# A change to a kernel

A Trainium2 kernel in Tile. Each change is traced through the code before it is run; then its result is given, and at the end why.

## The reference

~~~python
import jax, jax.numpy as jnp
from jax import lax
import numpy as np
D_MODEL = 1024
BATCH = 1
SEQ = 512
DEPTH = 1
HEAD_DIM = 64
N_Q_HEADS = 8
N_KV_HEADS = 2
Q_PER_KV = N_Q_HEADS // N_KV_HEADS
ATTN_WIDTH = N_Q_HEADS * HEAD_DIM
KV_WIDTH = N_KV_HEADS * HEAD_DIM
WINDOW = 128
ATTN_BLOCK = WINDOW
ROPE_THETA = 10000.0
CONV_WIDTH = D_MODEL - ATTN_WIDTH
CONV_K = 3
IN_PROJ_WIDTH = ATTN_WIDTH + 2 * KV_WIDTH + 3 * CONV_WIDTH
SPLITS = (ATTN_WIDTH, ATTN_WIDTH + KV_WIDTH, ATTN_WIDTH + 2 * KV_WIDTH,
          ATTN_WIDTH + 2 * KV_WIDTH + CONV_WIDTH, ATTN_WIDTH + 2 * KV_WIDTH + 2 * CONV_WIDTH)
PEER_HEADS = 8
PEER_KEYS = 128
PEER_EXPERTS = PEER_KEYS * PEER_KEYS
PEER_TOPK = 16
PEER_QDIM = 256
PEER_HALF = PEER_QDIM // 2
PEER_CHUNK = 128
N_MOD = 6
EPS = 1e-6
NEG = -1e30
kernel_name = "hymba_swa_sink_shortconv_peer_adaln"
def rmsnorm(x, g):
    x32 = x.astype(jnp.float32)
    y = x32 * lax.rsqrt(jnp.mean(x32 * x32, axis=-1, keepdims=True) + EPS)
    return (y * g.astype(jnp.float32)).astype(x.dtype)
def modulate(h, shift, scale):
    return h * (1.0 + scale[:, None, :]) + shift[:, None, :]
def rope(t, cos, sin):
    t1, t2 = jnp.split(t.astype(jnp.float32), 2, axis=-1)
    out = jnp.concatenate([t1 * cos - t2 * sin, t2 * cos + t1 * sin], axis=-1)
    return out.astype(t.dtype)
def sliding_window_attention(q, k, v, sinks):
    B, S = q.shape[0], q.shape[1]
    nb = S // ATTN_BLOCK
    qb = q.reshape(B, nb, ATTN_BLOCK, N_KV_HEADS, Q_PER_KV, HEAD_DIM)
    def band(t):
        tb = t.reshape(B, nb, ATTN_BLOCK, N_KV_HEADS, HEAD_DIM)
        prev = jnp.pad(tb, ((0, 0), (1, 0), (0, 0), (0, 0), (0, 0)))[:, :-1]
        return jnp.concatenate([prev, tb], axis=2)
    kb, vb = band(k), band(v)
    s = jnp.einsum('bnqhgd,bnkhd->bnhgqk', qb, kb).astype(jnp.float32) * (HEAD_DIM ** -0.5)
    qi = jnp.arange(ATTN_BLOCK)[:, None]
    kj = jnp.arange(2 * ATTN_BLOCK)[None, :]
    dist = qi + ATTN_BLOCK - kj
    blk = jnp.arange(nb)[:, None, None]
    valid = (dist >= 0) & (dist < WINDOW) & (blk * ATTN_BLOCK - ATTN_BLOCK + kj >= 0)
    s = jnp.where(valid[None, :, None, None], s, NEG)
    sink = sinks.astype(jnp.float32).reshape(1, 1, N_KV_HEADS, Q_PER_KV, 1, 1)
    m = jnp.maximum(jnp.max(s, axis=-1, keepdims=True), sink)
    e = jnp.exp(s - m)
    p = e / (jnp.sum(e, axis=-1, keepdims=True) + jnp.exp(sink - m))
    o = jnp.einsum('bnhgqk,bnkhd->bnqhgd', p.astype(v.dtype), vb)
    return o.reshape(B, S, ATTN_WIDTH)
def short_conv(h, w):
    S = h.shape[1]
    hp = jnp.pad(h, ((0, 0), (CONV_K - 1, 0), (0, 0)))
    y = w[0] * hp[:, 0:S]
    for k in range(1, CONV_K):
        y = y + w[k] * hp[:, k:k + S]
    return y
def peer(h, wq, subkeys, u_tab, v_tab):
    B, S, D = h.shape
    T = B * S
    xt = h.reshape(T, D)
    q = (xt @ wq).reshape(T, PEER_HEADS, 2, PEER_HALF)
    sc = jnp.einsum('thpd,hpkd->thpk', q, subkeys).astype(jnp.float32)
    vals, ids = lax.top_k(sc, PEER_TOPK)
    cand = (vals[:, :, 0, :, None] + vals[:, :, 1, None, :]).reshape(T, PEER_HEADS, PEER_TOPK * PEER_TOPK)
    cid = (ids[:, :, 0, :, None] * PEER_KEYS + ids[:, :, 1, None, :]).reshape(T, PEER_HEADS, PEER_TOPK * PEER_TOPK)
    top, pos = lax.top_k(cand, PEER_TOPK)
    idx = jnp.take_along_axis(cid, pos, axis=-1)
    g = jax.nn.softmax(top, axis=-1).astype(h.dtype)
    nc = T // PEER_CHUNK
    def expert_chunk(args):
        xc, ic, gc = args
        u = jnp.take(u_tab, ic, axis=0)
        a = jnp.einsum('chkd,cd->chk', u, xc)
        wgt = gc * jax.nn.gelu(a)
        vv = jnp.take(v_tab, ic, axis=0)
        return jnp.einsum('chk,chkd->cd', wgt, vv)
    out = lax.map(expert_chunk, (xt.reshape(nc, PEER_CHUNK, D),
                                 idx.reshape(nc, PEER_CHUNK, PEER_HEADS, PEER_TOPK),
                                 g.reshape(nc, PEER_CHUNK, PEER_HEADS, PEER_TOPK)))
    return out.reshape(B, S, D)
def setup_inputs(seed: int = 0) -> dict:
    key = jax.random.key(seed)
    ks = jax.random.split(key, 20)
    f32 = jnp.float32
    D = D_MODEL
    def nrm(k, shape, scale):
        return jax.random.normal(k, shape, f32) * scale
    return {
        "x": nrm(ks[0], (BATCH, SEQ, D), 1.0),
        "c": nrm(ks[1], (BATCH, D), 1.0),
        "positions": jnp.broadcast_to(jnp.arange(SEQ, dtype=jnp.int32)[None, :], (BATCH, SEQ)),
        "ada_w": nrm(ks[2], (DEPTH, D, N_MOD * D), 0.5 * D ** -0.5),
        "ada_b": nrm(ks[3], (DEPTH, N_MOD * D), 0.02),
        "norm1_g": 1.0 + nrm(ks[4], (DEPTH, D), 0.02),
        "w_in": nrm(ks[5], (DEPTH, D, IN_PROJ_WIDTH), D ** -0.5),
        "q_norm_g": 1.0 + nrm(ks[6], (DEPTH, HEAD_DIM), 0.02),
        "k_norm_g": 1.0 + nrm(ks[7], (DEPTH, HEAD_DIM), 0.02),
        "sinks": nrm(ks[8], (DEPTH, N_Q_HEADS), 0.5),
        "conv_w": nrm(ks[9], (DEPTH, CONV_K, CONV_WIDTH), CONV_K ** -0.5),
        "attn_out_g": 1.0 + nrm(ks[10], (DEPTH, ATTN_WIDTH), 0.02),
        "conv_out_g": 1.0 + nrm(ks[11], (DEPTH, CONV_WIDTH), 0.02),
        "w_out": nrm(ks[12], (DEPTH, D, D), D ** -0.5),
        "norm2_g": 1.0 + nrm(ks[13], (DEPTH, D), 0.02),
        "peer_wq": nrm(ks[14], (DEPTH, D, PEER_HEADS * PEER_QDIM), D ** -0.5),
        "peer_subkeys": nrm(ks[15], (DEPTH, PEER_HEADS, 2, PEER_KEYS, PEER_HALF), PEER_HALF ** -0.5),
        "peer_u": nrm(ks[16], (DEPTH, PEER_EXPERTS, D), D ** -0.5),
        "peer_v": nrm(ks[17], (DEPTH, PEER_EXPERTS, D), (PEER_HEADS * PEER_TOPK) ** -0.5),
    }
def reference(x, c, positions, ada_w, ada_b, norm1_g, w_in, q_norm_g, k_norm_g, sinks, conv_w,
              attn_out_g, conv_out_g, w_out, norm2_g, peer_wq, peer_subkeys, peer_u, peer_v):
    B, S, _ = x.shape
    inv_freq = ROPE_THETA ** (-jnp.arange(0, HEAD_DIM, 2, dtype=jnp.float32) / HEAD_DIM)
    ang = positions.astype(jnp.float32)[..., None] * inv_freq
    cos = jnp.cos(ang)[:, :, None, :]
    sin = jnp.sin(ang)[:, :, None, :]
    c_act = jax.nn.silu(c)
    for l in range(DEPTH):
        mod = c_act @ ada_w[l] + ada_b[l]
        shift1, scale1, gate1, shift2, scale2, gate2 = jnp.split(mod, N_MOD, axis=-1)
        h = modulate(rmsnorm(x, norm1_g[l]), shift1, scale1)
        proj = h @ w_in[l]
        q, k, v, cb, cc, cu = jnp.split(proj, SPLITS, axis=-1)
        q = rope(rmsnorm(q.reshape(B, S, N_Q_HEADS, HEAD_DIM), q_norm_g[l]), cos, sin)
        k = rope(rmsnorm(k.reshape(B, S, N_KV_HEADS, HEAD_DIM), k_norm_g[l]), cos, sin)
        v = v.reshape(B, S, N_KV_HEADS, HEAD_DIM)
        attn = sliding_window_attention(q, k, v, sinks[l])
        conv = cb * short_conv(cc * cu, conv_w[l])
        merged = jnp.concatenate([rmsnorm(attn, attn_out_g[l]), rmsnorm(conv, conv_out_g[l])], axis=-1)
        x = x + gate1[:, None, :] * (merged @ w_out[l])
        h2 = modulate(rmsnorm(x, norm2_g[l]), shift2, scale2)
        x = x + gate2[:, None, :] * peer(h2, peer_wq[l], peer_subkeys[l], peer_u[l], peer_v[l])
    return x
_drawn_inputs = setup_inputs
def setup_inputs(seed=0):
    import zlib
    import numpy as np
    out = dict(_drawn_inputs(seed))
    spreads = {}
    factors = {'norm1_g': 7.287,
     'q_norm_g': 8.0,
     'k_norm_g': 8.0,
     'sinks': 64.0,
     'attn_out_g': 8.0,
     'conv_out_g': 8.0,
     'norm2_g': 8.0,
     'peer_wq': 4.088,
     'peer_subkeys': 4.095,
     'peer_u': 4.596,
     'peer_v': 4.069}
    for name, (base, spread) in spreads.items():
        noise = np.random.default_rng([zlib.crc32(name.encode()), seed]).standard_normal(out[name].shape)
        drawn = base * np.exp(spread * noise) if base else spread * noise
        out[name] = __import__('jax').numpy.asarray(drawn.astype(out[name].dtype))
    for name, factor in factors.items():
        out[name] = (out[name] * factor).astype(out[name].dtype)
    return out
~~~

## The kernel

This version passes the check below. Parts that the changes do not touch are left out, as marked.

~~~python
import numpy as np
from contextlib import ExitStack
import concourse.bass as bass
import concourse.tile as tile
from concourse import mybir
F32 = mybir.dt.float32
F32R = mybir.dt.float32r
F16 = mybir.dt.float16
BF16 = mybir.dt.bfloat16
I32 = mybir.dt.int32
U32 = mybir.dt.uint32
AF = mybir.ActivationFunctionType
OP = mybir.AluOpType
X = mybir.AxisListType.X
PSUM = bass.MemoryType.PSUM
P = 128
T = 512
NCH = 4
D = 1024
DC = 8
ND = 3
TD = ND * P
# ... lines 23 to 33 stand in the diff
               ("cw", 12), ("sink", 8)):
    SM[_n] = (_o, _o + _w)
    _o += _w
NSM = _o
CS = {}
_o = 0
for _n, _w in (("ident", 128), ("iota", 128), ("invf", 1), ("blk", 128), ("perm", 128), ("mask", 256)):
    CS[_n] = (_o, _o + _w)
    _o += _w
NCS = _o
KEEP = 257
# ... lines 45 to 61 left out
def body(tc, p, dbg=None):
    nc = tc.nc
    es = ExitStack()
    def pool(name, bufs=1, **kw):
        st = ExitStack()
        return st.enter_context(tc.tile_pool(name=name, bufs=bufs, **kw)), st
    cp, cp_s = pool("cp")
    dp, dp_s = pool("dp", space=bass.MemoryType.DRAM)
# ... lines 70 to 78 stand in the diff
            nc.sync.dma_start(p[name], ap)
    def bank(name):
        return psm.tile([P, 512], F32, tag="m", name=name)
    cact = rt.tile([P, D], F32, name="cact", **R4)
    nc.sync.dma_start(cact, p["c"].partition_broadcast(P))
    xT = xp.tile([P, DC, T], F32, name="xT")
    for k in range(0, DC, 2):
        nc.sync.dma_start(xT[:, k:k + 2, :], p["xT"][:, k:k + 2, :])
    sm = cp.tile([P, NSM], F32, name="sm")
    nc.sync.dma_start(sm, p["small"])
    cst = cp.tile([P, KEEP], F32, name="cst")
    nc.sync.dma_start(cst, p["cst"][:, 0:KEEP])
    def S(n, i=None, w=1):
        a, b = SM[n]
        return sm[:, a:b] if i is None else sm[:, a + i:a + i + w]
# ... lines 94 to 96 left out
    ident = C("ident")
    ones = cp.tile([P, P], F32, name="ones")
# ... lines 99 to 101 left out
    iotaX = cp.tile([P, P, 4], F16, name="iotaX")
    nc.vector.tensor_copy(iotaX, C("iota")[:, :, None].to_broadcast([P, P, 4]))
    iotaA = cp.tile([P, 16, 16], F16, name="iotaA")
    nc.vector.tensor_copy(iotaA, C("iota")[:, 0:16, None].to_broadcast([P, 16, 16]))
    mod = cp.tile([P, 48], F32, name="mod")
    s1 = cp.tile([P, 8], F32, name="s1")
    s2 = cp.tile([P, 8], F32, name="s2")
    csig = rt.tile([P, D], F32, name="csig", **R4)
    nc.scalar.activation(csig, cact, AF.Exp, scale=-1.0)
# ... lines 111 to 180 stand in the diff
    ang = tmp("f")
    nc.vector.tensor_copy(ang, pos)
    nc.vector.tensor_scalar_mul(ang, ang, C("invf"))
    nr = tmp("f2")
    MAGIC = 12582912.0
    nc.vector.tensor_scalar_mul(nr, ang, float(1.0 / (2 * np.pi)))
# ... lines 187 to 191 left out
    for cc in (c1, c2, c3):
# ... lines 193 to 197 left out
    nc.vector.tensor_scalar(nr, nr, -1.0, float(np.pi / 2), op0=OP.mult, op1=OP.add)
    nc.scalar.activation(cosT, nr, AF.Sin)
    dump("d_cos", cosT)
    dump("d_sin", sinT)
    qT = a1.tile([P, 4, T], F32, name="qT")
    kT = a1.tile([P, T], F32, name="kT")
    vN = a1.tile([P, NCH, P], F32, name="vN")
# ... lines 205 to 242 stand in the diff
                ps = bank("sc")
                for i in range(2):
                    b = 2 * b2 + i
                    nc.tensor.matmul(ps[:, i * 256 + k0:(i + 1) * 256], qT[gp, b, n * P:(n + 1) * P],
                                     kT[gp, (n - 1) * P + k0:(n + 1) * P], start=True, stop=True)
                h = 4 * g + 2 * b2
                nc.vector.scalar_tensor_tensor(
                    s[:, h:h + 2, k0:], ps.rearrange("p (a k) -> p a k", a=2)[:, :, k0:], 0.125,
                    mask[:, None, k0:].to_broadcast([P, 2, nk]), op0=OP.mult, op1=OP.add)
        m = a1.tile([P, 8], F32, name="m", bufs=2)
        nc.vector.reduce_max(m, s[:, :, k0:], axis=X)
        nc.vector.tensor_max(m, m, S("sink"))
        nm = a1.tile([P, 8], F32, name="nm", bufs=2)
        nc.vector.tensor_scalar_mul(nm, m, -1.0)
        den = a1.tile([P, 8], F32, name="den", bufs=2)
        for h in range(8):
            nc.scalar.activation(s[:, h, k0:], s[:, h, k0:], AF.Exp, bias=nm[:, h:h + 1],
                                 accum_out=den[:, h:h + 1])
        es_ = a1.tile([P, 8], F32, name="es_", bufs=2)
        nc.vector.tensor_add(es_, S("sink"), nm)
# ... lines 263 to 328 stand in the diff
    iT = pp.tile([P, TD], F16, name="iT")
    jT = pp.tile([P, TD], F16, name="jT")
# ... lines 331 to 371 stand in the diff
            nc.vector.max_index(pos[:, c, 0:8], v0, cand[:, c, :])
            nc.vector.match_replace(cand[:, c, :], v0, cand[:, c, :], -3e38)
# ... lines 374 to 380 stand in the diff
        nc.vector.tensor_single_scalar(l2, pos, 3, op=OP.bitwise_and)
        nc.vector.tensor_single_scalar(l12, pos, 12, op=OP.bitwise_and)
        a, b, b1 = it("ra", F16), it("rb", F16), it("rb1", F32)
# ... lines 384 to 396 stand in the diff
        g = R["g"]
        v = R["v"]
        sh = [P, n, 8, 16]
        nc.vector.tensor_sub(g, v, v[:, :, :, 0:1].to_broadcast(sh))
        nc.scalar.activation(g, g, AF.Exp)
        z = rt.tile([P, n, 8], F32, tag=f"z{n}", name="z", bufs=1)
        nc.vector.reduce_sum(z, g, axis=X)
# ... lines 404 to 435 stand in the diff
    dump("d_j", Rd["j"])
    dump("d_g", Rd["g"])
    for c in range(ND):
        pt = bank("ijg")
        for k, x in enumerate("ijg"):
            nc.tensor.transpose(pt[:, k * P:(k + 1) * P], Rd[x][:, c].rearrange("p a b -> p (a b)"), ident)
        cs = slice(c * P, (c + 1) * P)
        nc.scalar.activation(iT[:, cs], pt[:, 0:P], AF.Copy)
# ... lines 444 to 487 stand in the diff
        vs = []
        for hf in range(2):
            vh = vp.tile([P, 512], F32R, tag="vh", name="vh", bufs=3)
            vl = vp.tile([P, 512], F32R, tag="vl", name="vl", bufs=3)
            split(vh, vl, raw[:, hf * 512:hf * 512 + 512])
# ... lines 493 to 499 stand in the diff
        wh = dn.tile([P, TD], F32R, tag="wwh", name="wwh", bufs=2)
        wl = dn.tile([P, TD], F32R, tag="wwl", name="wwl", bufs=2)
        split(wh, wl, w)
        for hf in range(2):
            vh, vl = vs[hf]
            for c in range(ND):
                cs = slice(c * P, (c + 1) * P)
                if j == 0:
                    acc[c, hf] = bank(f"o{c}{hf}")
                o = acc[c, hf]
                nc.tensor.matmul(o, wh[:, cs], vh, start=(j == 0), stop=False)
                nc.tensor.matmul(o, wh[:, cs], vl, start=False, stop=False)
                nc.tensor.matmul(o, wl[:, cs], vh, start=False, stop=(j == NJ - 1))
    def route_gather():
        for h in range(8):
            V = rt.tile([P, 1, 2, 16], F32, tag="Vg", name="Vg", bufs=1)
            I = rt.tile([P, 1, 2, 16], U32, tag="Ig", name="Ig", bufs=1)
            for q in range(2):
                level1(scg[h // 4][:, (2 * h + q) % 8, :], V, I, 0, q)
            level2(h, 1, V, I, Rg)
            yield
        weights(1, Rg)
        ef = rt.tile([P, P], F32, name="ef", bufs=1)
        fl = "p c a b -> p (c a b)"
        nc.vector.scalar_tensor_tensor(ef, Rg["j"].rearrange(fl), 128.0, Rg["i"].rearrange(fl),
                                       op0=OP.mult, op1=OP.add)
        ei = rt.tile([P, P], I32, name="ei", bufs=1)
        nc.vector.tensor_copy(ei, ef)
        yield
        def fetch(tab, k):
            t = rt.tile([P, D], F32, name="row", **R4)
            nc.gpsimd.indirect_dma_start(out=t, out_offset=None, in_=tab,
                                         in_offset=bass.IndirectOffsetOnAxis(ap=ei[:, k:k + 1], axis=0))
            return t
        av = rt.tile([P, P], F32, name="av", bufs=1)
        junk = rt.tile([P, D], BF16, name="junk", **R2)
        for k in range(P):
            t = fetch(p["uR"], k)
            nc.vector.scalar_tensor_tensor(junk, t, 1.0, h2N, op0=OP.mult, op1=OP.mult, accum_out=av[:, k:k + 1])
            yield
        nc.scalar.activation(av, av, AF.Gelu_apprx_tanh)
        nc.vector.tensor_mul(av, av, Rg["g"].rearrange(fl))
# ... lines 542 to 553 left out
        pr = rt.tile([P, D], F32, name="gate2", **R4)
# ... lines 555 to 563 left out
    def finish(c, halves):
        for k, o in enumerate(halves):
            hs = slice(k * 512, (k + 1) * 512)
            x1 = rt.tile([P, 512], F32, name="x1", **R2)
            nc.sync.dma_start(x1, x1s[c][:, hs])
            f = rt.tile([P, 512], F32, name="fo", **R2)
# ... lines 570 to 600 stand in the diff
    def rows(w):
        k, n = w.shape
        return np.ascontiguousarray(w.reshape(k // P, P, n // P, P).transpose(2, 1, 0, 3))
    def cols(v):
        return v.reshape(-1, P).T
    heads = np.concatenate([np.r_[64 * b:64 * b + 64, 64 * (b + 4):64 * (b + 4) + 64] for b in range(4)])
    A, KV = 512, 128
    conv0 = A + 2 * KV
    order = [heads, np.arange(A, conv0)]
    for m in range(4):
        for part in (1, 2, 0):
            order.append(conv0 + 512 * part + 128 * m + np.arange(128))
    merged = np.concatenate([heads, np.arange(512, 1024)])
    w_in = f["w_in"][0]
    sm = np.concatenate([
        cols(f["ada_b"][0]), cols(f["norm1_g"][0]), cols(f["norm2_g"][0]),
        np.tile(f["q_norm_g"][0], 2)[:, None], np.tile(f["k_norm_g"][0], 2)[:, None],
        cols(f["attn_out_g"][0][heads]), cols(f["conv_out_g"][0]),
        cols(f["conv_w"][0].reshape(-1)), np.tile(f["sinks"], (P, 1)),
    ], axis=1)
    u, v = f["peer_u"][0], f["peer_v"][0]
# ... lines 622 to 648 left out
~~~

## The check

Each version is built for the chip and then run in the instruction-level simulator with its race detector on. The run must end, and the outputs must be finite and agree with the reference within bounds. A version can fail by a data race, a semaphore race, a deadlock, NaN or inf, wrong values, a read of memory that it has not written, or a refusal by the build. The simulator fills memory that was never written with NaN and refuses most reads of bytes that still belong to an earlier tile. Tile gives a tile its slot at its first write; tiles of one tag take their slots in the order in which the code first writes them, while other ready work may be reordered; a deadlock over slots is found when the kernel is built.

## Change 1, to the kernel above

~~~diff
--- before.py
+++ after.py
@@ -23,11 +23,13 @@
 NEG = -1e30
 EPS = 1e-6
 NJ = 128
-JG = 8
-TB = 16
+JG = 4
+TB = 32
 NB = TD // TB
+HJ = NJ // 2
 GS = 32768.0
-RING = 25
+RING = 22
+PACE = 2.2
 SM = {}
 _o = 0
 for _n, _w in (("ada_b", 48), ("n1g", 8), ("n2g", 8), ("qg", 1), ("kg", 1), ("ag", 4), ("cg", 4),
@@ -70,9 +72,10 @@
     psm, psm_s = pool("psm", bufs=6, space=PSUM)
     psa, psa_s = pool("psa", bufs=2, space=PSUM)
     rt, rt_s = pool("rt", side="right")
-    R2 = dict(tag="s2", bufs=10)
+    R2 = dict(tag="s2", bufs=3)
     R4 = dict(tag="s4", bufs=6)
     wp, wp_s = pool("wp", side="right")
+    T2 = dict(tag="t2", bufs=9)
     xp, xp_s = pool("xp", side="right")
     def dump(name, ap):
         if dbg is not None and name in dbg:
@@ -111,70 +114,82 @@
     nc.vector.tensor_scalar_add(csig, csig, 1.0)
     nc.vector.reciprocal(csig, csig)
     nc.vector.tensor_mul(cact, csig, cact)
+    a1, a1_s = pool("a1")
+    cs2 = a1.tile([P, NCS - KEEP], F32, name="cs2")
+    blk, perm, mask = (cs2[:, CS[n][0] - KEEP:CS[n][1] - KEEP] for n in ("blk", "perm", "mask"))
+    turn = [0]
     def load_raw(src):
-        raw = wp.tile([P, DC, P], F32, tag="raw", bufs=4, name="raw")
+        raw = wp.tile([P, DC, P], F32, tag="raw", bufs=3, name="raw")
         nc.sync.dma_start(raw, src)
         return raw
-    def split_w(raw, eng=None):
-        h = wp.tile([P, DC, P], F32R, tag="wh", bufs=2, name="wh")
-        nc.scalar.activation(h, raw, AF.Copy)
-        l = wp.tile([P, DC, P], F32R, tag="wl", bufs=2, name="wl")
-        (eng or nc.vector).tensor_sub(l, raw, h.bitcast(F32))
-        return h, l
-    def mm3(ps, wh, wl, rh, rl, first=True, last=True, order=range(DC)):
-        order = list(order)
-        for n, k in enumerate(order):
-            a, b = first and n == 0, last and n == len(order) - 1
-            nc.tensor.matmul(ps, wh(k), rh(k), start=a, stop=False)
+    def split(h, l, f):
+        nc.scalar.activation(h, f, AF.Copy)
+        nc.vector.tensor_sub(l, f, h.bitcast(F32))
+    def weights_of(src, extra=True):
+        raw = load_raw(src)
+        turn[0] += 1
+        pl, t = (a1, "x") if extra and turn[0] % 2 else (wp, "w")
+        h = pl.tile([P, DC, P], F32R, tag=t + "h", bufs=2, name="wh")
+        l = pl.tile([P, DC, P], F32R, tag=t + "l", bufs=2, name="wl")
+        split(h, l, raw)
+        return (lambda k: h[:, k, :]), (lambda k: l[:, k, :])
+    def mm3(ps, w, rh, rl, ks=range(DC)):
+        wh, wl = w
+        for k in ks:
+            nc.tensor.matmul(ps, wh(k), rh(k), start=(k == 0), stop=False)
             nc.tensor.matmul(ps, wh(k), rl(k), start=False, stop=False)
-            nc.tensor.matmul(ps, wl(k), rh(k), start=False, stop=b)
-    def ada(lo, hi):
-        for b in range(lo, hi):
+            nc.tensor.matmul(ps, wl(k), rh(k), start=False, stop=(k == DC - 1))
+    def ada(cols):
+        for b in cols:
             raw = rt.tile([P, D], F32, name="ada", **R4)
             nc.sync.dma_start(raw, p["ada"][b])
             junk = rt.tile([P, D], BF16, name="junk", **R2)
-            nc.vector.scalar_tensor_tensor(junk, raw, 1.0, cact, op0=OP.mult,
-                                           op1=OP.mult, accum_out=mod[:, b:b + 1])
-        a = SM["ada_b"][0]
-        nc.vector.tensor_add(mod[:, lo:hi], mod[:, lo:hi], sm[:, a + lo:a + hi])
-    a1, a1_s = pool("a1")
-    cs2 = a1.tile([P, NCS - KEEP], F32, name="cs2")
-    nc.sync.dma_start(cs2, p["cst"][:, KEEP:])
-    blk, perm, mask = (cs2[:, CS[n][0] - KEEP:CS[n][1] - KEEP] for n in ("blk", "perm", "mask"))
+            nc.vector.scalar_tensor_tensor(junk, raw, 1.0, cact, op0=OP.mult, op1=OP.mult,
+                                           accum_out=mod[:, b:b + 1])
     def tmp(name):
-        return rt.tile([P, T], F32, name=name, **R2)
-    def rms(blocks, n, w=ones):
-        ps = bank("ssq")
-        for i, b in enumerate(blocks):
-            q = rt.tile([P, T], F32, **R2, name="sq")
-            nc.scalar.activation(q, b, AF.Square)
-            nc.tensor.matmul(ps, w, q, start=(i == 0), stop=(i == len(blocks) - 1))
-        r = rt.tile([P, T], F32, **R2, name="rstd")
+        return wp.tile([P, T], F32, name=name, **T2)
+    def square(ps, b, i, n, w=None):
+        q = tmp("sq")
+        nc.scalar.activation(q, b, AF.Square)
+        nc.tensor.matmul(ps, ones if w is None else w, q, start=(i == 0), stop=(i == n - 1))
+    def rstd(ps, n):
+        r = tmp("rstd")
         nc.scalar.activation(r, ps, AF.Sqrt, scale=1.0 / n, bias=eps)
         nc.vector.reciprocal(r, r)
         return r
-    def split(h, l, f, eng=None):
-        nc.scalar.activation(h, f, AF.Copy)
-        (eng or nc.vector).tensor_sub(l, f, h.bitcast(F32))
-    def modnorm(src, r, g, shift, hi, lo, after=None):
-        fs = []
-        for k in range(DC):
-            f = rt.tile([P, T], F32, **R2, name="f")
-            nc.vector.tensor_mul(f, src[:, k, :], r)
-            fs.append(f)
-        for k in range(DC):
-            f2 = fs[k]
-            nc.scalar.activation(f2, f2, AF.Identity, scale=g[:, k:k + 1], bias=shift[:, k:k + 1])
-            split(hi[:, k, :], lo[:, k, :], f2)
-            if after:
-                after(k, f2)
-    r1 = rms([xT[:, k, :] for k in range(DC)], D)
-    ada(0, 16)
-    nc.vector.scalar_tensor_tensor(s1, mod[:, 8:16], 1.0, S("n1g"), op0=OP.add, op1=OP.mult)
+    modv = mod.rearrange("p (a k) -> p a k", a=6)
+    adabv = S("ada_b").rearrange("p (a k) -> p a k", a=6)
+    ps = bank("ss1")
+    for k in range(DC):
+        square(ps, xT[:, k, :], k, DC)
+    r1 = rstd(ps, D)
+    fs = []
+    for k in range(DC):
+        f = tmp("f")
+        nc.vector.tensor_mul(f, xT[:, k, :], r1)
+        fs.append(f)
     hH = a1.tile([P, DC, T], F32R, tag="hH", name="hH")
     hL = a1.tile([P, DC, T], F32R, tag="hL", name="hL")
-    modnorm(xT, r1, s1, mod[:, 0:8], hH, hL)
-    pos = a1.tile([P, T], I32, name="pos")
+    hh, hl = (lambda k: hH[:, k, :]), (lambda k: hL[:, k, :])
+    FIRST = (4, 5, 0, 1)
+    pj, wj = {}, {}
+    for k in range(DC):
+        ada((k, 8 + k))
+        nc.vector.tensor_add(modv[:, 0:2, k], modv[:, 0:2, k], adabv[:, 0:2, k])
+        nc.vector.scalar_tensor_tensor(s1[:, k:k + 1], mod[:, 8 + k:9 + k], 1.0, S("n1g", k), op0=OP.add, op1=OP.mult)
+        nc.scalar.activation(fs[k], fs[k], AF.Identity, scale=s1[:, k:k + 1], bias=mod[:, k:k + 1])
+        split(hH[:, k, :], hL[:, k, :], fs[k])
+        if k < 4:
+            b = FIRST[k]
+            wj[b] = weights_of(p["w_in"][b])
+        if k == 4:
+            nc.sync.dma_start(cs2, p["cst"][:, KEEP:])
+    for b in FIRST:
+        pj[b] = bank("pj")
+    for k in range(DC):
+        for b in FIRST:
+            mm3(pj[b], wj[b], hh, hl, [k])
+    pos = tmp("pos").bitcast(I32)
     nc.sync.dma_start(pos, p["pos"].partition_broadcast(P))
     cosT = a1.tile([P, T], F32, name="cosT")
     sinT = a1.tile([P, T], F32, name="sinT")
@@ -205,38 +220,28 @@
     convT = a1.tile([P, 4, T], F32, name="convT")
     attnT = a1.tile([P, 4, T], F32, name="attnT")
     def proj(b):
-        wh, wl = split_w(load_raw(p["w_in"][b]))
+        w = weights_of(p["w_in"][b])
         ps = bank("pj")
-        mm3(ps, lambda k: wh[:, k, :], lambda k: wl[:, k, :], lambda k: hH[:, k, :], lambda k: hL[:, k, :])
+        mm3(ps, w, hh, hl)
         return ps
-    def qk(b, g, dst):
-        ps = proj(b)
-        r = rms([ps], 64, w=blk)
-        qn = tmp("f")
+    def qk1(ps, g):
+        ss = bank("ss")
+        square(ss, ps, 0, 1, blk)
+        r = rstd(ss, 64)
+        qn = tmp("qn")
         nc.vector.scalar_tensor_tensor(qn, ps, g, r, op0=OP.mult, op1=OP.mult)
+        return qn
+    def qk2(qn, dst):
         pr = bank("rot")
         nc.tensor.matmul(pr, perm, qn, start=True, stop=True)
-        t1 = tmp("f2")
-        nc.vector.tensor_mul(t1, qn, cosT)
-        t2 = tmp("f3")
+        t2 = tmp("t2")
         nc.vector.tensor_mul(t2, pr, sinT)
-        nc.vector.tensor_add(dst, t1, t2)
-    qk(4, S("kg"), kT)
-    pv = proj(5)
-    vT = tmp("f")
-    nc.scalar.activation(vT, pv, AF.Copy)
-    pt = bank("vt")
-    for c in range(NCH):
-        nc.tensor.transpose(pt[:, c * P:(c + 1) * P], vT[:, c * P:(c + 1) * P], ident)
-    nc.scalar.activation(vN.rearrange("p a b -> p (a b)"), pt, AF.Copy)
-    for b in range(4):
-        qk(b, S("qg"), qT[:, b, :])
-    dump("d_qT", qT)
-    dump("d_kT", kT)
-    def attention(n):
+        nc.vector.tensor_mul(qn, qn, cosT)
+        nc.vector.tensor_add(dst, qn, t2)
+    def attend1(n):
         k0 = 0 if n else P
         nk = 256 - k0
-        s = a1.tile([P, 8, 256], F32, tag="s", name="s", bufs=1)
+        s = a1.tile([P, 8, 256], F32, tag="s", name="s", bufs=2)
         for g in range(2):
             gp = slice(64 * g, 64 * g + 64)
             for b2 in range(2):
@@ -263,66 +268,161 @@
         nc.scalar.activation(es_, es_, AF.Exp)
         nc.vector.tensor_add(den, den, es_)
         nc.vector.reciprocal(den, den)
+        for h in range(8):
+            nc.vector.tensor_scalar_mul(s[:, h, k0:], s[:, h, k0:], den[:, h:h + 1])
+        return s
+    def attend2(n, s):
+        k0 = 0 if n else P
         po = bank("po")
-        for g in range(2):
+        ptr, pT = {}, {}
+        def turned(h):
+            ptr = bank("pT")
+            for kb in range(k0 // P, 2):
+                nc.tensor.transpose(ptr[:, kb * P:(kb + 1) * P], s[:, h, kb * P:(kb + 1) * P], ident)
+            pT[h] = a1.tile([P, 256], F32, tag="pT", name="pT", bufs=4)
+            nc.scalar.activation(pT[h][:, k0:], ptr[:, k0:256], AF.Copy)
+        def product(h):
+            g, b = divmod(h, 4)
             gp = slice(64 * g, 64 * g + 64)
-            for b in range(4):
-                h = 4 * g + b
-                nc.vector.tensor_scalar_mul(s[:, h, k0:], s[:, h, k0:], den[:, h:h + 1])
-                ptr = bank("pT")
-                for kb in range(k0 // P, 2):
-                    nc.tensor.transpose(ptr[:, kb * P:(kb + 1) * P], s[:, h, kb * P:(kb + 1) * P], ident)
-                pT = a1.tile([P, 256], F32, tag="pT", name="pT", bufs=3)
-                nc.scalar.activation(pT[:, k0:], ptr[:, k0:256], AF.Copy)
-                for kb in range(k0 // P, 2):
-                    nc.tensor.matmul(po[gp, b * P:(b + 1) * P], vN[:, n - 1 + kb, gp],
-                                     pT[:, kb * P:(kb + 1) * P], start=(kb == k0 // P), stop=(kb == 1))
+            for kb in range(k0 // P, 2):
+                nc.tensor.matmul(po[gp, b * P:(b + 1) * P], vN[:, n - 1 + kb, gp],
+                                 pT[h][:, kb * P:(kb + 1) * P], start=(kb == k0 // P), stop=(kb == 1))
+        for h in range(8):
+            turned(h)
+            if h > 2:
+                product(h - 3)
+        for h in range(5, 8):
+            product(h)
         nc.scalar.activation(attnT[:, :, n * P:(n + 1) * P], po.rearrange("p (a b) -> p a b", a=4), AF.Copy)
-    def conv(m):
-        pc = proj(6 + 3 * m)
-        cc = tmp("f")
-        nc.scalar.activation(cc, pc, AF.Copy)
-        pu = proj(7 + 3 * m)
-        hb = a1.tile([P, T + 2], F32, tag="hb", name="hb", bufs=1)
-        nc.vector.memset(hb[:, 0:2], 0.0)
-        nc.vector.tensor_mul(hb[:, 2:], pu, cc)
-        y = tmp("f2")
-        nc.vector.tensor_scalar_mul(y, hb[:, 0:T], S("cw", m))
-        for k in (1, 2):
-            nc.vector.scalar_tensor_tensor(y, hb[:, k:k + T], S("cw", 4 * k + m), y, op0=OP.mult, op1=OP.add)
-        pb = proj(8 + 3 * m)
-        nc.vector.tensor_mul(convT[:, m, :], pb, y)
-    attention(0)
-    attention(1)
-    conv(0)
-    ada(16, 24)
-    attention(2)
-    conv(1)
-    ada(24, 32)
-    attention(3)
-    conv(2)
-    ada(32, 40)
-    conv(3)
-    ada(40, 48)
+    cv = {}
+    def conv(m, part):
+        ps = proj(6 + 3 * m + part)
+        if part == 0:
+            cv[m] = tmp("cc")
+            nc.scalar.activation(cv[m], ps, AF.Copy)
+        elif part == 1:
+            hb = a1.tile([P, T + 2], F32, tag="hb", name="hb", bufs=1)
+            nc.vector.memset(hb[:, 0:2], 0.0)
+            nc.vector.tensor_mul(hb[:, 2:], ps, cv[m])
+            y = cv[m] = tmp("y")
+            nc.vector.tensor_scalar_mul(y, hb[:, 0:T], S("cw", m))
+            for k in (1, 2):
+                nc.vector.scalar_tensor_tensor(y, hb[:, k:k + T], S("cw", 4 * k + m), y, op0=OP.mult, op1=OP.add)
+        else:
+            nc.vector.tensor_mul(convT[:, m, :], ps, cv.pop(m))
+    rest = list(range(16, 48))
+    def more_ada(n=2):
+        ada(rest[:n])
+        del rest[:n]
+    q = {}
+    q[4] = qk1(pj[4], S("kg"))
+    vT = tmp("vT")
+    nc.scalar.activation(vT, pj[5], AF.Copy)
+    q[0] = qk1(pj[0], S("qg"))
+    pj[2] = proj(2)
+    pt = bank("vt")
+    for c in range(NCH):
+        nc.tensor.transpose(pt[:, c * P:(c + 1) * P], vT[:, c * P:(c + 1) * P], ident)
+    nc.scalar.activation(vN.rearrange("p a b -> p (a b)"), pt, AF.Copy)
+    qk2(q[4], kT)
+    q[1] = qk1(pj[1], S("qg"))
+    pj[3] = proj(3)
+    qk2(q[0], qT[:, 0, :])
+    q[2] = qk1(pj[2], S("qg"))
+    more_ada()
+    conv(0, 0)
+    qk2(q[1], qT[:, 1, :])
+    q[3] = qk1(pj[3], S("qg"))
+    more_ada()
+    conv(0, 1)
+    qk2(q[2], qT[:, 2, :])
+    qk2(q[3], qT[:, 3, :])
+    more_ada()
+    conv(0, 2)
+    dump("d_qT", qT)
+    dump("d_kT", kT)
+    sa = {}
+    sa[0] = attend1(0)
+    for x in ((1, 0), (1, 1)):
+        more_ada()
+        conv(*x)
+    sa[1] = attend1(1)
+    more_ada()
+    conv(1, 2)
+    attend2(0, sa[0])
+    more_ada()
+    conv(2, 0)
+    sa[2] = attend1(2)
+    more_ada()
+    conv(2, 1)
+    attend2(1, sa[1])
+    more_ada()
+    conv(2, 2)
+    sa[3] = attend1(3)
+    more_ada()
+    conv(3, 0)
+    attend2(2, sa[2])
+    for x in ((3, 1), (3, 2)):
+        more_ada()
+        conv(*x)
+    ssc = bank("ssc")
+    for k in range(3):
+        square(ssc, convT[:, k, :], k, 4)
+    attend2(3, sa[3])
+    square(ssc, convT[:, 3, :], 3, 4)
     dump("d_attnT", attnT)
     dump("d_convT", convT)
-    nc.vector.scalar_tensor_tensor(s2, mod[:, 32:40], 1.0, S("n2g"), op0=OP.add, op1=OP.mult)
-    dump("d_mod", mod)
     mH = a1.tile([P, DC, T], F32R, tag="hH", name="mH")
     mL = a1.tile([P, DC, T], F32R, tag="hL", name="mL")
-    for o, src, g in ((0, attnT, "ag"), (4, convT, "cg")):
-        r = rms([src[:, k, :] for k in range(4)], 512)
+    def part_norm(ss, src, g, o):
+        r = rstd(ss, 512)
         for k in range(4):
             f = tmp("f")
             nc.vector.scalar_tensor_tensor(f, src[:, k, :], S(g, k), r, op0=OP.mult, op1=OP.mult)
             split(mH[:, o + k, :], mL[:, o + k, :], f)
+    part_norm(ssc, convT, "cg", 0)
+    ssa = bank("ssa")
+    for k in range(4):
+        square(ssa, attnT[:, k, :], k, 4)
+    py, wo = {}, {}
+    mh, ml = (lambda k: mH[:, k, :]), (lambda k: mL[:, k, :])
+    def out_half(b, half):
+        if half == 0:
+            wo[b] = weights_of(p["w_out"][b])
+            py[b] = bank("py")
+        mm3(py[b], wo[b], mh, ml, range(4 * half, 4 * half + 4))
+    HEAD = 4
+    for b in range(HEAD):
+        out_half(b, 0)
+    part_norm(ssa, attnT, "ag", 4)
+    more_ada(len(rest))
+    nc.vector.tensor_add(mod[:, 16:48], mod[:, 16:48], S("ada_b")[:, 16:48])
+    nc.vector.scalar_tensor_tensor(s2, mod[:, 32:40], 1.0, S("n2g"), op0=OP.add, op1=OP.mult)
+    dump("d_mod", mod)
+    x1s = dp.tile([NCH, P, D], F32, name="x1s")
+    def spill(half):
+        for c in range(NCH):
+            ps = bank("xt")
+            for i in range(4):
+                nc.tensor.transpose(ps[:, i * P:(i + 1) * P], xT[:, 4 * half + i, c * P:(c + 1) * P], ident)
+            xn = tmp("xn")
+            nc.scalar.activation(xn, ps, AF.Copy)
+            nc.sync.dma_start(x1s[c][:, half * 512:(half + 1) * 512], xn)
+    ss2 = bank("ss2")
     for b in range(DC):
-        wh, wl = split_w(load_raw(p["w_out"][b]))
-        ps = bank("py")
-        mm3(ps, lambda k: wh[:, k, :], lambda k: wl[:, k, :], lambda k: mH[:, k, :], lambda k: mL[:, k, :])
-        nc.vector.scalar_tensor_tensor(xT[:, b, :], ps, mod[:, 16 + b:17 + b], xT[:, b, :], op0=OP.mult, op1=OP.add)
+        if b >= HEAD:
+            out_half(b, 0)
+        out_half(b, 1)
+        nc.vector.scalar_tensor_tensor(xT[:, b, :], py.pop(b), mod[:, 16 + b:17 + b], xT[:, b, :],
+                                       op0=OP.mult, op1=OP.add)
+        if b:
+            square(ss2, xT[:, b - 1, :], b - 1, DC)
+        if b == 5:
+            spill(0)
+    square(ss2, xT[:, 7, :], 7, DC)
+    spill(1)
+    dump("d_x1T", xT)
     a1_s.close()
-    dump("d_x1T", xT)
     pp, pp_s = pool("pp")
     h2H = pp.tile([P, DC, T], F32R, name="h2H")
     h2L = pp.tile([P, DC, T], F32R, name="h2L")
@@ -331,41 +431,56 @@
     g1T = pp.tile([P, TD], F16, name="g1T")
     g2T = pp.tile([P, TD], F16, name="g2T")
     h2N = rt.tile([P, D], F32, name="h2N", **R4)
+    r2 = rstd(ss2, D)
     pg = [bank("pg0"), bank("pg1")]
-    def after(k, f2):
-        nc.tensor.transpose(pg[k // 4][:, (k % 4) * P:(k % 4 + 1) * P], f2[:, TD:T], ident)
-    r2 = rms([xT[:, k, :] for k in range(DC)], D)
-    modnorm(xT, r2, s2, mod[:, 24:32], h2H, h2L, after)
+    fs = []
+    for k in range(DC):
+        f = tmp("f")
+        nc.vector.tensor_mul(f, xT[:, k, :], r2)
+        fs.append(f)
+    for k in range(DC):
+        nc.scalar.activation(fs[k], fs[k], AF.Identity, scale=s2[:, k:k + 1], bias=mod[:, 24 + k:25 + k])
+        split(h2H[:, k, :], h2L[:, k, :], fs[k])
+        nc.tensor.transpose(pg[k // 4][:, (k % 4) * P:(k % 4 + 1) * P], fs[k][:, TD:T], ident)
     for k in range(2):
         nc.scalar.activation(h2N[:, k * 512:(k + 1) * 512], pg[k], AF.Copy)
-    x1s = dp.tile([NCH, P, D], F32, name="x1s")
-    for c in range(NCH):
-        for k in range(2):
-            ps = bank("xt")
-            for i in range(4):
-                nc.tensor.transpose(ps[:, i * P:(i + 1) * P], xT[:, 4 * k + i, c * P:(c + 1) * P], ident)
-            xn = rt.tile([P, 512], F32, name="xn", **R2)
-            nc.scalar.activation(xn, ps, AF.Copy)
-            nc.sync.dma_start(x1s[c][:, k * 512:(k + 1) * 512], xn)
     xp_s.close()
     up, up_s = pool("up")
+    rp, rp_s = pool("rp", side="right")
+    ring = {}
+    lead = [0]
+    def first():
+        j = lead[0]
+        if j == NJ:
+            return
+        lead[0] += 1
+        raw = up.tile([P, DC, P], F32, tag="ur", name="ur", bufs=2)
+        nc.sync.dma_start(raw, p["uL"][j])
+        uh = up.tile([P, DC, P], F32R, tag="uh", name="uh", bufs=2)
+        ul = up.tile([P, DC, P], F32R, tag="ul", name="ul", bufs=2)
+        split(uh, ul, raw)
+        ps = psa.tile([P, TD], F32, tag="a", name="pa")
+        mm3(ps, ((lambda k: uh[:, k, :]), (lambda k: ul[:, k, :])), lambda k: h2H[:, k, 0:TD], lambda k: h2L[:, k, 0:TD])
+        ring[j] = up.tile([P, TD], F32, tag="ge", name="ge", bufs=RING)
+        nc.scalar.activation(ring[j], ps, AF.Gelu_apprx_tanh)
     def level1(sc, V, I, c, q):
         v0, v1 = V[:, c, q, 0:8], V[:, c, q, 8:16]
         nc.vector.max(v0, sc)
         nc.vector.max_index(I[:, c, q, 0:8], v0, sc)
-        rest = rt.tile([P, P], F32, tag="rest", name="rest", bufs=3)
+        rest = rt.tile([P, P], F32, tag="rest", name="rest", bufs=2)
         nc.vector.match_replace(rest, v0, sc, -3e38)
         nc.vector.max(v1, rest)
         nc.vector.max_index(I[:, c, q, 8:16], v1, rest)
     def level2(h, n, V, I, R):
-        cand = rt.tile([P, n, 112], F32, name="cand", **R2)
+        pl = rp if n == ND else rt
+        cand = pl.tile([P, n, 112], F32, tag=f"cand{n}", name="cand", bufs=1)
         nc.vector.tensor_add(cand[:, :, 0:64].rearrange("p c (a b) -> p c a b", a=4),
                              V[:, :, 0, 0:4, None].to_broadcast([P, n, 4, 16]),
                              V[:, :, 1, None, :].to_broadcast([P, n, 4, 16]))
         nc.vector.tensor_add(cand[:, :, 64:112].rearrange("p c (a b) -> p c a b", a=12),
                              V[:, :, 0, 4:16, None].to_broadcast([P, n, 12, 4]),
                              V[:, :, 1, None, 0:4].to_broadcast([P, n, 12, 4]))
-        pos = rt.tile([P, n, 16], U32, tag=f"pos{n}", name="pos", bufs=1)
+        pos = pl.tile([P, n, 16], U32, tag=f"pos{n}", name="pos", bufs=1)
         for c in range(n):
             v0, v1 = R["v"][:, c, h, 0:8], R["v"][:, c, h, 8:16]
             nc.vector.max(v0, cand[:, c, :])
@@ -374,7 +489,7 @@
             nc.vector.max(v1, cand[:, c, :])
             nc.vector.max_index(pos[:, c, 8:16], v1, cand[:, c, :])
         def it(name, dt):
-            return rt.tile([P, n, 16], dt, tag=f"{name}{n}", name=name, bufs=1)
+            return pl.tile([P, n, 16], dt, tag=f"{name}{n}", name=name, bufs=1)
         p4, p2, l2, l12 = (it(x, U32) for x in ("p4", "p2", "l2", "l12"))
         nc.vector.tensor_single_scalar(p4, pos, 4, op=OP.logical_shift_right)
         nc.vector.tensor_single_scalar(p2, pos, 2, op=OP.logical_shift_right)
@@ -384,13 +499,13 @@
         nc.vector.scalar_tensor_tensor(a, p2, -12.0, p4, op0=OP.add, op1=OP.max)
         nc.vector.scalar_tensor_tensor(b1, pos, 64.0, l12, op0=OP.is_lt, op1=OP.mult)
         nc.vector.tensor_add(b, b1, l2)
-        If = rt.tile([P, n, 2, 16], F32, tag=f"If{n}", name="If", bufs=1)
+        If = pl.tile([P, n, 2, 16], F32, tag=f"If{n}", name="If", bufs=1)
         nc.vector.tensor_copy(If, I)
         for q, r, dst in ((0, a, R["i"]), (1, b, R["j"])):
-            eq = rt.tile([P, n, 16, 16], F16, name="eq", **R2)
+            eq = pl.tile([P, n, 16, 16], F16, tag=f"eq{n}", name="eq", bufs=1)
             nc.vector.tensor_tensor(eq, iotaA[:, None, :, :].to_broadcast([P, n, 16, 16]),
                                     r[:, :, None, :].to_broadcast([P, n, 16, 16]), op=OP.is_equal)
-            pr = rt.tile([P, n, 16, 16], F16, name="pr", **R2)
+            pr = pl.tile([P, n, 16, 16], F16, tag=f"pr{n}", name="pr", bufs=1)
             nc.vector.tensor_mul(pr, eq, If[:, :, q, :, None].to_broadcast([P, n, 16, 16]))
             nc.vector.reduce_sum(dst[:, :, h, :], pr.rearrange("p c a s -> p c s a"), axis=X)
     def weights(n, R):
@@ -404,32 +519,45 @@
         nc.vector.reciprocal(z, z)
         nc.vector.tensor_mul(g, g, z[:, :, :, None].to_broadcast(sh))
     def results(n):
-        pl = wp if n == ND else rt
+        pl = rp if n == ND else rt
         return {x: pl.tile([P, n, 8, 16], F32, tag=f"R{x}{n}", name=f"R{x}{n}") for x in "vijg"}
     Rd, Rg = results(ND), results(1)
     scg = [rt.tile([P, 8, P], F32, name=f"scg{k}", **R4) for k in range(2)]
-    for h in range(8):
-        V = rt.tile([P, ND, 2, 16], F32, tag="V", name="V", bufs=2)
-        I = rt.tile([P, ND, 2, 16], U32, tag="I", name="I", bufs=2)
-        for q in range(2):
-            hp = 2 * h + q
-            wh, wl = split_w(load_raw(p["wq"][hp]), nc.gpsimd)
-            sk = rt.tile([P, P], F32, tag="sk", name="sk", bufs=2)
-            nc.sync.dma_start(sk, p["sk"][hp])
-            ps = bank("pq")
-            wH, wL = (lambda k: wh[:, k, :]), (lambda k: wl[:, k, :])
-            mm3(ps, wH, wL, lambda k: h2H[:, k, :], lambda k: h2L[:, k, :])
-            qs = rt.tile([P, T], F32, name="qs", **R2)
-            nc.scalar.activation(qs, ps, AF.Copy)
-            pc = bank("psc")
-            for c in range(NCH):
-                nc.tensor.matmul(pc[:, c * P:(c + 1) * P], qs[:, c * P:(c + 1) * P], sk, start=True, stop=True)
-            sc = rt.tile([P, ND, P], F32, name="scd", **R2)
-            nc.scalar.activation(sc, pc[:, 0:TD].rearrange("p (c k) -> p c k", c=ND), AF.Copy)
-            nc.scalar.activation(scg[hp // 8][:, hp % 8, :], pc[:, TD:T], AF.Copy)
-            for c in range(ND):
-                level1(sc[:, c, :], V, I, c, q)
-        level2(h, ND, V, I, Rd)
+    VI = {}
+    def query(hp):
+        w = weights_of(p["wq"][hp], False)
+        sk = rp.tile([P, P], F32, tag="sk", name="sk", bufs=3)
+        nc.sync.dma_start(sk, p["sk"][hp])
+        ps = bank("pq")
+        mm3(ps, w, lambda k: h2H[:, k, :], lambda k: h2L[:, k, :])
+        qs = tmp("qs")
+        nc.scalar.activation(qs, ps, AF.Copy)
+        return qs, sk
+    def scores(hp, qs, sk):
+        h, q = divmod(hp, 2)
+        if q == 0:
+            VI[0] = rp.tile([P, ND, 2, 16], F32, tag="V", name="V", bufs=2)
+            VI[1] = rp.tile([P, ND, 2, 16], U32, tag="I", name="I", bufs=2)
+        pc = bank("psc")
+        for c in range(NCH):
+            nc.tensor.matmul(pc[:, c * P:(c + 1) * P], qs[:, c * P:(c + 1) * P], sk, start=True, stop=True)
+        sc = tmp("scd")[:, 0:TD].rearrange("p (c k) -> p c k", c=ND)
+        nc.scalar.activation(sc, pc[:, 0:TD].rearrange("p (c k) -> p c k", c=ND), AF.Copy)
+        nc.scalar.activation(scg[hp // 8][:, hp % 8, :], pc[:, TD:T], AF.Copy)
+        for c in range(ND):
+            level1(sc[:, c, :], VI[0], VI[1], c, q)
+        if q:
+            level2(h, ND, VI[0], VI[1], Rd)
+    last = None
+    for hp in range(16):
+        now = query(hp)
+        if last:
+            scores(hp - 1, *last)
+        last = now
+        if hp > 1:
+            first()
+    scores(15, *last)
+    first()
     weights(ND, Rd)
     dump("d_v", Rd["v"])
     dump("d_i", Rd["i"])
@@ -444,44 +572,40 @@
         nc.scalar.activation(jT[:, cs], pt[:, P:2 * P], AF.Copy)
         nc.scalar.activation(g1T[:, cs], pt[:, 2 * P:3 * P], AF.Copy, scale=GS)
         nc.vector.scalar_tensor_tensor(g2T[:, cs], pt[:, 2 * P:3 * P], GS, g1T[:, cs], op0=OP.mult, op1=OP.subtract)
+    rp_s.close()
     wp_s.close()
     gb, gb_s = pool("gb")
-    ring = {}
     acc = {}
-    Gd = dp.tile([NB, P, NJ, TB], F32, name="Gd")
-    def build_batch(bt):
-        ts_ = slice(bt * TB, (bt + 1) * TB)
-        sh = [P, TB // 4, P, 4]
-        def tok(x):
+    Gd = dp.tile([2, NB, P, HJ, TB], F32, name="Gd")
+    stage = [None]
+    def build(half, bt, ps_of):
+        ts_ = slice(bt * 16, (bt + 1) * 16)
+        def tok(x, sh):
             return x[:, ts_].rearrange("p (b t) -> p b t", t=4)[:, :, None, :].to_broadcast(sh)
-        def onehot(name, n=2):
-            return gb.tile(sh, F16, tag=name, name=name, bufs=n)
-        A, B, B1, B2 = onehot("A"), onehot("B", 1), onehot("B1"), onehot("B2")
-        it = iotaX[:, None, :, :].to_broadcast(sh)
-        nc.vector.tensor_tensor(A, it, tok(iT), op=OP.is_equal)
-        nc.vector.tensor_tensor(B, it, tok(jT), op=OP.is_equal)
-        nc.vector.tensor_mul(B1, B, tok(g1T))
-        nc.vector.tensor_mul(B2, B, tok(g2T))
-        st = gb.tile([P, NJ, TB], F32, tag="st", name="st", bufs=2)
-        for b in range(TB // 4):
-            ps = bank("gps")
-            for t in range(4):
-                o = ps[:, t * P:(t + 1) * P]
-                nc.tensor.matmul(o, A[:, b, :, t], B1[:, b, :, t], start=True, stop=False)
-                nc.tensor.matmul(o, A[:, b, :, t], B2[:, b, :, t], start=False, stop=True)
-            nc.scalar.activation(st[:, :, 4 * b:4 * b + 4], ps.rearrange("p (t j) -> p j t", t=4), AF.Copy,
+        sA, sB = [P, 4, P, 4], [P, 4, HJ, 4]
+        A = gb.tile(sA, F16, tag="A", name="A", bufs=2)
+        nc.vector.tensor_tensor(A, iotaX[:, None, :, :].to_broadcast(sA), tok(iT, sA), op=OP.is_equal)
+        B = gb.tile(sB, F16, tag="B", name="B", bufs=1)
+        nc.vector.tensor_tensor(B, iotaX[:, None, half * HJ:(half + 1) * HJ, :].to_broadcast(sB), tok(jT, sB),
+                                op=OP.is_equal)
+        B1 = gb.tile(sB, F16, tag="B1", name="B1", bufs=2)
+        nc.vector.tensor_mul(B1, B, tok(g1T, sB))
+        B2 = gb.tile(sB, F16, tag="B2", name="B2", bufs=2)
+        nc.vector.tensor_mul(B2, B, tok(g2T, sB))
+        if bt % 2 == 0:
+            stage[0] = gb.tile([P, HJ, TB], F32, tag="st", name="st", bufs=1)
+        for e in range(2):
+            ps = ps_of()
+            for t in range(8):
+                b, tt = divmod(8 * e + t, 4)
+                o = ps[:, t * HJ:(t + 1) * HJ]
+                nc.tensor.matmul(o, A[:, b, :, tt], B1[:, b, :, tt], start=True, stop=False)
+                nc.tensor.matmul(o, A[:, b, :, tt], B2[:, b, :, tt], start=False, stop=True)
+            t0 = (bt % 2) * 16 + e * 8
+            nc.scalar.activation(stage[0][:, :, t0:t0 + 8], ps.rearrange("p (t j) -> p j t", t=8), AF.Copy,
                                  scale=1.0 / GS)
-        nc.sync.dma_start(Gd[bt], st)
-    def first(j, eng=None):
-        raw = up.tile([P, DC, P], F32, tag="ur", name="ur", bufs=2)
-        nc.sync.dma_start(raw, p["uL"][j])
-        uh = up.tile([P, DC, P], F32R, tag="uh", name="uh", bufs=2)
-        ul = up.tile([P, DC, P], F32R, tag="ul", name="ul", bufs=2)
-        split(uh, ul, raw, eng)
-        ps = psa.tile([P, TD], F32, tag="a", name="pa")
-        mm3(ps, lambda k: uh[:, k, :], lambda k: ul[:, k, :], lambda k: h2H[:, k, 0:TD], lambda k: h2L[:, k, 0:TD])
-        ring[j] = up.tile([P, TD], F32, tag="ge", name="ge", bufs=RING)
-        nc.scalar.activation(ring[j], ps, AF.Gelu_apprx_tanh)
+        if bt % 2:
+            nc.sync.dma_start(Gd[half, bt // 2], stage[0])
     def second(j):
         raw = vp.tile([P, D], F32, tag="vr", name="vr", bufs=2)
         nc.sync.dma_start(raw, p["vL"][j])
@@ -493,7 +617,7 @@
             vs.append((vh, vl))
         if j % JG == 0:
             G[0] = dn.tile([P, NB, JG, TB], F32, tag="G", name="G", bufs=2)
-            nc.sync.dma_start(G[0], Gd[:, :, j:j + JG, :].rearrange("b p j t -> p b j t"))
+            nc.sync.dma_start(G[0], Gd[j // HJ, :, :, j % HJ:j % HJ + JG, :].rearrange("b p j t -> p b j t"))
         w = dn.tile([P, TD], F32, tag="w", name="w", bufs=1)
         sp = "p (b t) -> p b t"
         nc.vector.tensor_mul(w.rearrange(sp, t=TB), ring.pop(j).rearrange(sp, t=TB), G[0][:, :, j % JG, :])
@@ -570,31 +694,32 @@
             nc.vector.tensor_mul(f, o, gate2[:, hs])
             nc.vector.tensor_add(f, f, x1)
             nc.sync.dma_start(p["out"][c * P:(c + 1) * P, hs], f)
-    lead = 0
-    LEAD = RING - 1
-    for bt in range(NB):
-        build_batch(bt)
-        while lead < (bt + 1) * LEAD // NB:
-            first(lead, nc.gpsimd)
-            lead += 1
-    gb_s.close()
+    for bt in range(TD // 16):
+        build(0, bt, lambda: bank("gps"))
+        if bt % 2 and lead[0] < RING - 1:
+            first()
     dn, dn_s = pool("dn")
     vp, vp_s = pool("vp", side="right")
     G = [None]
     gate2 = gate_rows()
     gth = route_gather()
+    todo = 0.0
+    bt = 0
     for j in range(NJ):
-        if lead < NJ:
-            first(lead)
-            lead += 1
+        first()
         second(j)
-        for _ in range(3 if j % 4 else 2):
+        if j >= 4 and j % 2 == 0 and bt < TD // 16:
+            build(1, bt, lambda: psa.tile([P, 512], F32, tag="a", name="gps2"))
+            bt += 1
+        todo += PACE
+        while todo >= 1:
+            todo -= 1
             next(gth, None)
     for _ in gth:
         pass
     for c in range(ND):
         finish(c, [acc[c, 0], acc[c, 1]])
-    for s in (vp_s, dn_s, up_s, pp_s, rt_s, psa_s, psm_s, dp_s, cp_s):
+    for s in (vp_s, dn_s, gb_s, up_s, pp_s, rt_s, psa_s, psm_s, dp_s, cp_s):
         s.close()
 def layout(i):
     f = {k: np.asarray(v) for k, v in i.items()}
~~~

### Trace

1. Hunks in order.
- Constants: `JG = 4`, `TB = 32` (so `NB = 12`), `HJ = 64`, `RING = 22`, `PACE`.
- Pools: tag `s2` goes from 10 to 3 slots, and tag `t2` with 9 slots appears in `wp`.
- Front end: `weights_of` alternates tags `xh`/`xl` (a1) and `wh`/`wl` (wp). `mm3` takes a list of k. `ada` takes columns. The norm is interleaved with `ada`, `pos` moves to `t2`, and four `pj` banks open together.
- Attention is split into `attend1`/`attend2` (tag `s` 2 slots, `pT` 4), and conv into parts.
- The merged norm becomes `part_norm`, w_out goes in halves, and `spill` and `ss2` move inside a1.
- h2 norm is inline. Pool `rp` and an early `first` appear. `level2` gets its own tags.
- Queries are pipelined. `Gd` gains a half axis, with `build` on 16 tokens and 64 experts columns.
- The main loop interleaves `build(1, ...)` on `psa`; `gb` closes at the end.

2. Tag `t2`, first norm. Eight `sq`, one `rstd`, then eight `f`: `r1` and `fs[0..7]` make 9 live tiles in 9 slots. Each `f` reuses a dead `sq`. `pos` is written afterwards, when `r1` has had its last read. No slot cycle.

3. `ada((k, 8 + k))` writes mod columns k and 8+k, and `modv[:, 0:2, k]` names exactly those two. `s1[:, k:k + 1]` is written before the Identity reads it. Later, `rest` has 32 columns; 12 calls of `more_ada()` take 24, and `more_ada(len(rest))` takes 8 before the add of `S("ada_b")[:, 16:48]`. Each column gets its bias once.

4. Weights. Turns 1 to 4 serve `FIRST` as x, w, x, w, two slots each, all four live. Blocks 2 and 3 and twelve conv parts bring the count to 18. `out_half` heads take turns 19 to 22, again x, w, x, w. `wo[4]` then waits for `wo[0]`, whose second half is at b = 0, ahead of it in code. No cycle.

5. PSUM accumulation. `mm3(pj[b], wj[b], hh, hl, [k])` starts at k = 0 and stops at k = 7, and each of the four groups has its own bank, so one start does not clear another's bits (the Trainium skill, PSUM page, gives the bank × quadrant clearing). `ssc` stays open across `attend2(3)`, beside `po` and rotating `pT`: within 6 banks. At the heads, `ssa` and four `py` make five. `ss2` is first written at b = 1, after `ssa` was read by `rstd`.

6. Attention. `sa[0]`, `sa[1]` occupy both `s` slots; `attend1(2)` follows `attend2(0)`, and `attend1(3)` follows `attend2(1)`. `product(h - 3)` with four `pT` slots: at h = 3, tiles 0 to 3 are live and tile 0 is consumed before tile 4 is written. Closed.

7. The merged operand. Which chunk of `mH` holds which branch? The old loop was `for o, src, g in ((0, attnT, "ag"), (4, convT, "cg"))`: attention in chunks 0 to 3, convolution in 4 to 7. The new lines are `part_norm(ssc, convT, "cg", 0)` and `part_norm(ssa, attnT, "ag", 4)`, with `split(mH[:, o + k, :], mL[:, o + k, :], f)`. Convolution now sits in chunks 0 to 3 and attention in 4 to 7.

8. Does the other operand swap too? `weights_of` returns `h[:, k, :]` from `p["w_out"][b]`, and `mh` is `mH[:, k, :]`, both by the same plain k. `out_half` uses `range(4 * half, 4 * half + 4)` for both. The layout still has `merged = np.concatenate([heads, np.arange(512, 1024)])`, unchanged, and the diff touches no layout line after `f = {k: ...}`. The lines that apply `merged` are left out, but they are untouched, and with the old order they gave the right product, so w_out chunks 0 to 3 belong to attention rows. At k = 0, half 0, the kernel multiplies the `convT[:, 0]` chunk by the attention head rows of w_out; at k = 4 it multiplies attention by convolution rows. All eight chunks are mismatched. The sum is finite and different. The gains are scaled by 8, so the error in x1 is the size of the branch itself, and it also alters the h2 routing.

9. Would the build stop earlier over space? The peak is the a1 phase, in bytes per partition, tiles padded to 32. cp: 3776 (sm 384, cst 1056, ones 512, iotaX 1024, iotaA 512, mod 192, s1, s2, and 32 for eps, whose line is left out). rt: s2 6144, s4 24576, routing tags 7040, so 37760. wp: 12288 + 16384 + 18432 = 47104. xp: 16384. a1: cs2 2048, xh/xl 16384, hH/hL 32768, cos/sin 4096, qT 8192, kT and vN 4096, convT and attnT 16384, s 16384, pT 4096, hb 2080, small 256, so 106784. The total is 211808 against about 208 KiB: about 1,000 to spare, on the printed lines.

10. Later phases. Main loop: cp and rt 41536, pp 35840, up 8192 + 16384 + 33792 = 58368, gb 8192 + 2048 + 8192 + 8192 = 26624, dn 19968, vp 20480: 202816. Fits. Pool closing orders hold: `rp` before `wp` on the right; dn, gb, up, pp on the left.

11. Ring. `first` runs 14 times in the query loop and once after: 15. The build loop adds six up to 21. At j = 0, `first()` makes 22 live in 22 slots, then `second(0)` pops one before tile 22 is written. No deadlock.

12. `build`. `o = ps[:, t * HJ:(t + 1) * HJ]`, t to 7, ends at 512, one bank. Each pair of start and accumulate finishes before the next start. `stage[0]` columns run 0, 8, 16, 24. `build(1, bt)` runs for even j from 4 to 50; `Gd[1]` is first read at j = 64. At j = 60, the slice is `Gd[0, :, :, 60:64]`, in bounds. `psa` tiles alternate between `a` users in code order, and six `acc` banks hold psm alone. Closed.

13. `first` and `weights_of(..., False)` avoid a1 after it closes. `spill(0)` at b = 5 reads xT chunks 0 to 3, already final; `spill(1)` follows b = 7. `s2` with 3 slots covers `x1` and `fo`. Its uses in the left-out lines cannot be judged.

14. Weighing. The space margin is thin but positive, and the slot orders close. The one fault that is certain on every schedule is the swapped branch order against unchanged w_out rows in steps 7 and 8. The kernel is expected to build, run to its end, and give finite wrong outputs.

Verdict before the run: it gives wrong values (chance of passing: 4 in 100).

### Result

The version gave wrong values.

~~~text
output 0 (1, 512, 1024): relative error 1.413e+00 (under 2e-2 is asked for); farthest at (0, 166, 403): 95.46658325195312 for -105.40611267089844
~~~

## Trying a fix

Steps 7 and 8 found this: `part_norm` puts convolution in chunks 0 to 3, while `merged` keeps attention rows there. Relative error 1.413 covers output 0; 95.47 for -105.41 at (0, 166, 403) is its farthest element. Reordering `merged` keeps the convolution-first schedule.

~~~diff
--- before.py
+++ after.py
@@ -736,5 +736,5 @@
         for part in (1, 2, 0):
             order.append(conv0 + 512 * part + 128 * m + np.arange(128))
-    merged = np.concatenate([heads, np.arange(512, 1024)])
+    merged = np.concatenate([np.arange(512, 1024), heads])
     w_in = f["w_in"][0]
     sm = np.concatenate([
~~~

Each `w_out` row chunk should now meet its own branch, and `start` at k = 0 still comes first in every group. The gains use `heads` separately, so they stay aligned. No tile, slot or byte count changes. The lines that use `merged` are left out: likely they only permute `w_out` rows. A second numeric fault could have been hidden, but the printed index arithmetic shows none. Chance of passing: 91 in 100.

The patched version passed the check.

The run confirms the reordered `merged`: the outputs agree with the reference within bounds; it was not run on a chip. The patch cures the fault and gives up no overlap and no part of the change. The other place to mend, the offsets 0 and 4 of `part_norm`, would, if the convolution is still to come first, need `out_half` to take chunks 4 to 7 first, and `mm3` to set `start` at k = 4 and `stop` at k = 3. The forecast guessed at the left-out lines that use `merged`; the pass bears that out.

## Why change 1 failed

The deciding rule is the code's: a contraction needs both operands in one chunk order. The Trainium skill's TensorE page agrees, giving a matmul as `lhsT.T @ rhs`. Before the change, attention at offset 0 and convolution at 4 matched the host's `merged`, which protected these lines. The gains are independent of that order. A chip would compute the same wrong sums (not run).

The trace in hindsight. The verdict before the run was right. Steps 7 and 8 decided it, and both hold. The counts that bear on space and slots also hold on recount: `first` 15 times before the build loop and 21 after it, and `build(1, bt)` from j = 4 to 50.

Step 8 rested on left-out lines for how `merged` reaches w_out; the pass of the patched version, which differs in that one layout line, bears it out. Step 9 took `eps` from a left-out line, and step 13 left the hidden `s2` uses open. The first run reached an output, so space and slot order were no obstacle. The pass showed no second fault.

To carry over. When a change reorders the chunks of a matmul's contraction operand on the chip, check that the host layout orders the other operand's rows the same way, even if the diff does not touch the layout.
